# A change to a kernel

A Trainium2 kernel in Tile. Each change is traced through the code before it is run; then its result is given, and at the end why.

## The inputs

From the reference program:

~~~python
D_MODEL = 1024
BATCH = 1
SEQ = 512
DEPTH = 2
N_EVEN = (DEPTH + 1) // 2
N_ODD = DEPTH // 2
EPS = 1e-6
ROPE_THETA = 10000.0
BLOCK = 128
A_HEADS = 8
A_KV_HEADS = 2
A_GROUP = A_HEADS // A_KV_HEADS
A_HEAD_DIM = D_MODEL // 16
A_WINDOW = 128
A_WIDTH = A_HEADS * A_HEAD_DIM
A_KV_WIDTH = A_KV_HEADS * A_HEAD_DIM
B_WIDTH = D_MODEL // 2
POOL_WINDOWS = (2, 4, 8, 16)
B_GROUPS = len(POOL_WINDOWS)
B_GROUP_DIM = B_WIDTH // B_GROUPS
EVEN_IN = A_WIDTH + 2 * A_KV_WIDTH + B_WIDTH
C_HEADS = 8
C_NOPE = 64
C_ROPE = 32
C_VDIM = 64
C_Q_RANK = D_MODEL // 4
C_KV_RANK = D_MODEL // 8
C_WIDTH = C_HEADS * C_VDIM
D_WIDTH = D_MODEL // 2
D_BLOCKS = 8
D_BLOCK_DIM = D_WIDTH // D_BLOCKS
CONV_WIDTH = 4
LRU_C = 8.0
ODD_IN = C_Q_RANK + C_KV_RANK + C_ROPE + 2 * D_WIDTH
D_FF = 4 * D_MODEL
F32 = jnp.float32
DEPTH_2 = 1
PLE_DIM = 256
D_MIX = D_MODEL
HEAD_DIM = 64
RMS_EPS = 1e-6
CONV_W = D_MIX // 4
CONV_K = 3
NSA_HEADS = 6
NSA_KV_HEADS = 2
NSA_GROUP = NSA_HEADS // NSA_KV_HEADS
def setup_inputs(seed=0):
    out = dict(first_inputs(seed))
    for name, value in second_inputs(seed + 1).items():
        if name != "x":
            out[name + "_2"] = value
    return out
def setup_inputs(seed=0):
    import zlib
    import numpy as np
    out = dict(_drawn_inputs(seed))
    spreads = {}
    factors = {'e_norm_mix': 4.451,
     'e_sink': 8.0,
     'e_pool_scale': 4.474,
     'o_norm_mix': 3.407,
     'o_g_cq': 8.0,
     'o_g_ckv': 8.0,
     'o_conv_b': 10.306,
     'o_lru_ba': 64.0,
     'o_lru_bx': 64.0,
     'final_norm': 7.958,
     'conv_b_2': 28.294,
     'norm_mlp': 6.632,
     'norm_mix_2': 5.162,
     'cmp_pe_2': 23.27,
     'p_2': 8.0,
     'w_ple_gate_2': 8.0,
     'w_ple_proj_2': 8.0}
    for name, (base, spread) in spreads.items():
        noise = np.random.default_rng([zlib.crc32(name.encode()), seed]).standard_normal(out[name].shape)
        drawn = base * np.exp(spread * noise) if base else spread * noise
        out[name] = __import__('jax').numpy.asarray(drawn.astype(out[name].dtype))
    for name, factor in factors.items():
        out[name] = (out[name] * factor).astype(out[name].dtype)
    return out
~~~

## The kernel

This version passes the check below. Parts that the changes do not touch are left out, as marked.

~~~python
import math
from contextlib import ExitStack
import numpy as np
import concourse.bass as bass
import concourse.tile as tile
from concourse import mybir
from concourse._compat import with_exitstack
F32 = mybir.dt.float32
F32R = mybir.dt.float32r
BF16 = mybir.dt.bfloat16
AF = mybir.ActivationFunctionType
ALU = mybir.AluOpType
# ... lines 13 to 15 left out
T = 512
D = 1024
# ... lines 18 to 21 left out
_PRM = (
    ("e_norm", 8), ("o_norm", 8), ("n_mlp0", 8), ("n_mlp1", 8), ("n_fin", 8),
    ("n_mix2", 8), ("n_fin2", 8), ("pscale", 4), ("g_cq", 2), ("g_ckv", 1),
    ("cw", 16), ("cb", 4), ("ba", 8), ("bx", 8), ("lam", 8),
# ... lines 26 to 33 left out
_CST = (
    ("ident", 128), ("perm", 128), ("icnt", 64), ("v_cmp", 4),
    ("cos64", 512), ("sin64", 512), ("tqe", 512), ("tqo", 512), ("tk", 512),
# ... lines 37 to 47 left out
def _wadd(name, cols):
    _WT[name] = len(_WN)
    _WN.append((name, cols))
# ... lines 51 to 101 left out
def _layout(inp):
# ... lines 103 to 135 left out
    for d in range(2):
        for t, nm in enumerate(("o_lru_wa", "o_lru_wx")):
            for c in range(4):
                for s in range(2):
                    lru[64 * s:64 * s + 64, c * 4 + d * 2 + t, 64 * s:64 * s + 64] = \
                        f[nm][0, d, 2 * c + s]
    w["lru"] = lru.reshape(P, 2048)
    uq = f["o_w_uq"][0]
    for i in range(2):
        blocks = []
        for hd in range(4 * i, 4 * i + 4):
            nope, rp = ar(96 * hd, 96 * hd + 64), ar(96 * hd + 64, 96 * hd + 96)
            rot = np.roll(rp, -16)
            blocks.append(np.concatenate([rp, rot, nope] if hd % 2 else [nope, rp, rot]))
# ... lines 150 to 190 left out
    put("ba", _vec(f["o_lru_ba"][0]))
    put("bx", _vec(f["o_lru_bx"][0]))
# ... lines 193 to 201 left out
def _constants():
# ... lines 203 to 227 left out
    put("tk", np.concatenate([cs[:64], sn[:64]]))
    ic = np.zeros((4, 2, 8))
    for g, wd in enumerate((2, 4, 8, 16)):
        tt = np.arange(T)
        cnt = np.clip(tt + wd // 2, 0, T) - np.clip(tt - wd // 2, 0, T)
# ... lines 233 to 249 left out
_TUNE = {
    "a": dict(slack=2, gc=0.3, gt=-0.6, gw=-0.5, low=1, lat=0.1, wide=1, mm=4, sc=2, tr=5, av=2, ahead=3,
              streams=3, share=0.1),
    "b": dict(slack=0.5, gc=0.4, gt=0, gw=0, low=4, lat=0.15, wide=2, mm=4, sc=4, tr=4, av=2),
    "c": dict(slack=4, gc=0, gt=-0.4, gw=0.6, low=4, lat=0.1, wide=2, mm=4, sc=4, tr=3, av=2, ahead=7,
              streams=2, share=0, pf=2, rl=3),
    "d": dict(slack=0.5, gc=0.4, gt=0, gw=0, low=4, lat=0.15, wide=2, mm=4, sc=4, tr=4, av=2),
    "e": dict(slack=6, gc=0.4, gt=0, gw=0, low=10, lat=0.1, wide=2, mm=5, sc=2, tr=3, av=3, ahead=4,
              streams=1, share=0.1),
    "f": dict(slack=0.5, gc=0.3, gt=-1, gw=0, low=6, lat=0.1, wide=2, mm=4, sc=3, tr=4, av=3, ahead=6,
              streams=2, share=0, pf=1, rl=3),
}
class _Task:
    def __init__(self, gen, low):
        self.gen, self.low, self.due, self.done = gen, low, 0.0, False
class _Engine:
# ... lines 266 to 269 left out
    def cost(self, name, a, k):
# ... lines 271 to 274 left out
        if self.kind == "S":
            us = 0.06 + n / 1090.0 + (0.09 if "accum_out" in k else 0.0)
            fn = str(a[2]).split(".")[-1]
            tab = {"Exp": "e", "Tanh": "e", "Sigmoid": "s", "Sqrt": "q"}.get(fn)
# ... lines 279 to 303 left out
class _Flow:
# ... lines 305 to 312 left out
    def go(self, gen, low=False):
        t = _Task(gen, low)
        t.due = self.now + 0.1
        self.tasks.append(t)
        return t
    def chains(self):
        self.pump()
        for t in [t for t in self.tasks if not t.low] + [t for t in self.tasks if t.low]:
            if t.due <= self.now and not (t.low and max(e.free for e in self.engines) > self.now + self.low):
                self.last = 0.0
                try:
                    d = next(t.gen)
                    if d == "low":
                        t.low = True
# ... lines 327 to 386 left out
    live = list(gens)
# ... lines 388 to 402 left out
def tile_hybrid(ctx: ExitStack, tc: tile.TileContext, wt, xT, pT, prm_d, cst_d, out):
# ... lines 404 to 408 left out
    go = fl.go
    V, S, G = (_Engine(fl, e, k) for e, k in ((nc.vector, "V"), (nc.scalar, "S"), (nc.gpsimd, "G")))
    fl.engines = (V, S, G)
    cons = ctx.enter_context(tc.tile_pool(name="cons", bufs=1))
# ... lines 413 to 423 left out
    def blk(name="b", dt=F32, n=T):
        return bp.tile([P, TB], dt, tag="b", bufs=NB, name=uid(name))[:, 0:n]
    def small(n, name="s", dt=F32):
        return sp.tile([P, n], dt, tag=f"s{n}", bufs=24, name=uid(name))
    held = dict(mm=0, sc=0, tr=0, av=0)
# ... lines 429 to 435 left out
        return pp.tile([P, T], F32, tag="ps", bufs=8, name=uid(tag))
# ... lines 437 to 444 left out
    def give(tag):
        banks.append(max(fl.now, fl.last) + 0.1)
# ... lines 447 to 472 left out
    def copy(out, src, scale=None):
        n, ps = width(out), src.space == PSUM
        sc = 1.0 if scale is None else scale
        e = first((S, 0.06 + n / 1090.0), *(() if ps else ((G, 0.07 + n * 0.00117 + fl.gc),)))
        if e is S:
            S.activation(out, src, AF.Copy, scale=sc)
        else:
            G.tensor_scalar(out, src, sc, 1.0, op0=ALU.mult, op1=ALU.mult)
    def tt(op, out, a, b, bias=None):
        n = width(out)
        if PSUM in (a.space, b.space):
            e = V
        else:
            e = first((V, 0.07 + n / 960.0), (G, 0.07 + n * 0.00227 + (fl.gt if bias is None else bias)))
        e.tensor_tensor(out, a, b, op=op)
    NRAW, NSPLIT, AHEAD = 4, 4, 3
    units, order = {}, []
    class Unit:
# ... lines 491 to 499 left out
        def load(self):
# ... lines 501 to 507 left out
            self.at.append(wl["dma"] + 2.0)
# ... lines 509 to 538 left out
        def split(self):
# ... lines 540 to 546 left out
            for (c0, c1), t in zip(self.parts, self.at):
# ... lines 548 to 551 left out
                tt(ALU.subtract, self.lo[:, c0:c1], r[:, c0:c1], f(self.hi[:, c0:c1]), fl.gw)
# ... lines 553 to 565 left out
    def plan(*names):
        for nm in names:
            for i in range((_WN[_WT[nm]][1] + 1023) // 1024):
                order.append(unit(nm, i))
    ahead = []
    def keep_ahead(n, *names):
        us = iter([unit(nm, i) for nm in names for i in range((_WN[_WT[nm]][1] + 1023) // 1024)])
        def chain():
            for u in us:
                if u.task is None and u.raw is None:
                    ahead.append(u)
                    yield from u.keep()
        for _ in range(n):
            go(chain(), low=True)
    def pump():
# ... lines 581 to 593 left out
        for i, u in enumerate(order[:AHEAD]):
            if u.kept is not None:
                continue
            if u.task is None and wl["split"] + wl["due"] < NSPLIT and u.raw is not None and u.at[0] <= fl.now \
                    and (i == 0 or max(S.free, V.free) <= fl.now + fl.slack):
# ... lines 599 to 604 left out
        def at(self, c, n, keep=False):
# ... lines 606 to 624 left out
    for c in range(NC):
        x.append(blk("x"))
        (nc.scalar if c == 0 else nc.sync).dma_start(x[c], xT[:, c, :])
        wl["dma"] = max(wl["dma"], fl.now) + 0.73
        x_at.append(wl["dma"] + 2.0)
# ... lines 630 to 642 left out
    def PR(name, i=0, n=1):
        o, w = _PO[name]
        return prm[:, o + i:o + i + n]
# ... lines 646 to 651 left out
    def masks(*names):
        ts = [C(nm, 512) for nm in names]
        yield 18.0
        for nm, t in zip(names, ts):
            o = {"m_lo": 128, "m_d4": 640, "m_d16": 1152}[nm]
# ... lines 657 to 665 left out
        ps = pp.tile([P, T], F32, tag="ps", bufs=8, name="warm")
# ... lines 667 to 669 left out
    S.activation(nhalf[:, 0:1], onec, AF.Copy, scale=-0.5)
    def split_ps(ps, hi, lo, scale=None):
        copy(hi, ps, scale)
        yield
        if scale is None:
            tt(ALU.subtract, lo, ps, f(hi))
        else:
            V.scalar_tensor_tensor(lo, ps, scale, f(hi), op0=ALU.mult, op1=ALU.subtract)
    def split_to(act, ps, scale=None):
        act.hi, act.lo = blk("hi", F32R), blk("lo", F32R)
        yield from split_ps(ps, act.hi, act.lo, scale)
        yield
        act.done = True
    def mm3g(ps, w, b, nk, mv, m=P, bw=P, base=0, cs=slice(0, T), keep=False):
# ... lines 684 to 686 left out
    def mm3(ps, w, c, a, start, stop, m=P, bw=P, cs=slice(0, T), keep=False):
# ... lines 688 to 701 left out
    class SumSq:
# ... lines 703 to 705 left out
        def add(self, src, scale=None):
# ... lines 707 to 709 left out
            if scale is not None:
                S.activation(sq, src, AF.Square, scale=scale)
            elif src.space == PSUM or first((S, 0.53), (G, 1.23)) is S:
                S.activation(sq, src, AF.Square)
# ... lines 714 to 716 left out
            self.parts.append(sq)
            self.n -= 1
        def total(self):
            while self.n or len(self.parts) > 1:
# ... lines 721 to 724 left out
                tt(ALU.add, a, a, b)
                yield
                self.parts.append(a)
# ... lines 728 to 736 left out
    def rstd_c(r, ss, n):
        s = yield from ss.tok()
        v = small(4, "ms")
        V.tensor_scalar(v, s, 1.0 / n, EPS, op0=ALU.mult, op1=ALU.add)
# ... lines 741 to 747 left out
        ps = yield from takec("tr")
# ... lines 749 to 761 left out
    def v_stack(z):
        ps = yield from takec("tr")
# ... lines 764 to 767 left out
        for i in range(2):
# ... lines 769 to 771 left out
            r.append((v, src))
# ... lines 773 to 806 left out
    class Head:
        def __init__(self, passes, rng, masks, v, scale=1.0, nsink=None, sink=None, gate=None):
            self.passes, self.rng, self.masks, self.v = passes, rng, masks, v
            self.scale, self.nsink, self.sink, self.gate = scale, nsink, sink, gate
            self.done = False
            self.join = None
        def expo(self, qbs, ps):
            sc = self.scale
            for qb, o in qbs:
                n = self.pr[qb].shape[1]
                c = self.nm[:, qb:qb + 1]
# ... lines 818 to 824 left out
            for qb, o in qbs:
                n = self.pr[qb].shape[1]
                S.activation(self.pr[qb], ps[:, o:o + n], AF.Exp, bias=self.nm[:, qb:qb + 1], scale=sc,
# ... lines 828 to 830 left out
        def score(self):
            self.nm, self.den = small(4, "nm"), small(4, "den")
            self.pr = [None] * NQ
            tasks = []
            for bn in BINS[self.rng]:
# ... lines 836 to 838 left out
                for qb in bn:
                    k0, k1 = self.rng(qb)
                    self.pr[qb] = t[:, o:o + k1 - k0]
                    qbs.append((qb, o))
                    o += k1 - k0
                for i, (q, k) in enumerate(self.passes):
                    for qb, o in qbs:
                        k0, k1 = self.rng(qb)
                        mm(ps[:, o:o + k1 - k0], q[:, qb * P:(qb + 1) * P], k[:, k0:k1],
                           i == 0 and qb == bn[0], i == len(self.passes) - 1, r_us(k1 - k0))
                    if i == 0:
                        for where, m in self.masks.get(bn, ()):
                            mm(where(ps), identb, m, False, False, r_us(width(m)))
                tasks.append(go(self.expo(qbs, ps)))
                yield
            go(self.join(self, tasks) if self.join is not None else self.finish(tasks))
        def finish(self, tasks):
            yield from waitc(*tasks)
            if self.sink is not None:
                es = small(4, "es")
                S.activation(es, self.nm, AF.Exp, bias=self.sink, scale=1.0)
# ... lines 860 to 946 left out
    def at(i, n=1, step=1):
# ... lines 948 to 960 left out
    def residual(c, ps, then=None, prev=None):
# ... lines 962 to 965 left out
        tt(ALU.add, x[c], x[c], ps)
# ... lines 967 to 987 left out
    def next_norm(gcol, *sums):
        h = acts()
        def then(c):
            go(split_to(h[c], x[c], gcol(c)))
            for ss, sc in sums:
                go(ss.add(x[c], None if sc is None else sc(c)))
# ... lines 994 to 997 left out
    def start(c):
        while fl.now < x_at[c]:
            yield 0.1
        yield from split_to(h[c], x[c], PR("e_norm", c))
    def sums():
        for c in range(NC):
            yield from waitc(h[c])
            go(ss.add(x[c]))
# ... lines 1006 to 1011 left out
    def rope_tables():
        yield from waitc(rb)
        tt(ALU.mult, cosr, cosr, rb.t)
        tt(ALU.mult, sinr, sinr, rb.t)
# ... lines 1016 to 1020 left out
    def first_masks():
        yield from masks("m_lo")
        V.tensor_copy(mb[:, 0:128], ident)
        V.tensor_scalar(nsink, PR("sink", 0, 8), -1.0, None, op0=ALU.mult)
# ... lines 1025 to 1027 left out
    def rope64(ps, then):
        zs = blk("zs")
        S.activation(zs, ps, AF.Copy)
# ... lines 1031 to 1036 left out
        tt(ALU.mult, a, zs, cosr)
# ... lines 1038 to 1040 left out
        tt(ALU.add, a, a, b_)
# ... lines 1042 to 1052 left out
    def kv_blocks():
        w = weights("ein2")
        kps = yield from take("mm")
        ps = yield from take("mm")
# ... lines 1057 to 1061 left out
        def vchain(ps=ps):
# ... lines 1063 to 1067 left out
            v0.append((yield from v_stack(z)))
# ... lines 1069 to 1078 left out
    def pool_chain(g, ps, wpl):
# ... lines 1080 to 1089 left out
        while s < wd:
            nx = blk("us", n=TB)
            n -= s
            tt(ALU.add, nx[:, :n], cur[:, :n], cur[:, s:s + n])
# ... lines 1094 to 1108 left out
        def mul():
            ps2 = yield from take("mm")
            yield from mm3g(ps2, wpl, g, 1, [a])
            def evac():
                yield from split_to(yhl[g], ps2, PR("pscale", g))
                give("mm")
            go(evac())
        fill.insert(0, mul())
    fill = [q_blocks(), pooling(), out_proj("eout", yhl, 0)]
    yz = {}
    def store(hd, base, post=None):
        def done(po):
            i = hd // 2
            if i not in yz:
                yz[i] = [blk("ya"), 0]
            y = yz[i][0]
            yield from combine(po, y[64 * (hd % 2):64 * (hd % 2) + 64])
            yz[i][1] += 1
            if yz[i][1] == 2:
                del yz[i]
                if post is not None:
                    yield from post(i, y)
                yield from split_to(yhl[base + i], y)
        return done
    def job0(hd):
        st = {}
        def score():
            g = hd // 4
            q = qs[hd]
            st["h"] = Head([(q, ks[g][0]), (q, ks[g][1])], band3, band3_masks, lambda kb: v0[0](kb, g),
                           SC64, nsink=nsink[:, hd:hd + 1], sink=PR("sink", hd))
            return st["h"].score()
        return (lambda: hd in qs and 1 in ks and v0 and nmask.done, score,
                lambda: st["h"].apply(done=store(hd, 4)))
    fl.phase("a")
    fl.run(kv_blocks(), None)
    fl.run(attend([job0(i) for i in range(8)], fl.ahead, fl.streams), fill, fl.share)
    ss = SumSq(NC)
    h, then = next_norm(lambda c: PR("n_mlp0", c), (ss, None))
    fill.append(out_proj("eout", yhl, 1, then))
    plan(*[f"m0_{t}_{g}_{i}" for g in range(4) for t in (1, 2) for i in range(4)])
    plan("oin0", "oin1", "lru", "oin4", "oin5", "oin2", "oin3", "ukv0", "uq0", "ukv1", "uq1",
         *[f"oout{i}" for i in range(4)])
    fl.finish(fill)
    def mlp(l, h, rb, then):
        for g in range(4):
            us = acts()
            for i in range(4):
                w = weights(f"m{l}_1_{g}_{i}")
                for b in range(2):
                    ps = yield from take("mm")
                    yield from mm3g(ps, w, b, NC, h)
                    def act(ps=ps, u=us[2 * i + b]):
                        yield from waitc(rb)
                        a = blk("ma")
                        V.scalar_tensor_tensor(a, ps, 0.0, rb.t, op0=ALU.max, op1=ALU.mult)
                        give("mm")
                        yield
                        u.hi, u.lo = blk("uh", F32R), blk("ul", F32R)
                        S.activation(u.hi, a, AF.Square)
                        tt(ALU.mult, a, a, a)
                        yield
                        tt(ALU.subtract, u.lo, a, f(u.hi))
                        yield
                        u.done = True
                    go(act())
            for i in range(4):
                w = weights(f"m{l}_2_{g}_{i}")
                for b in range(2):
                    ps = yield from take("mm")
                    yield from mm3g(ps, w, b, NC, us)
                    go(residual(2 * i + b, ps, then if g == 3 else None))
    xs = [dp.tile([NC, P, T], F32, name=f"xs{i}") for i in range(2)]
    def reload(i):
        def one(c):
            x[c] = blk("x")
            nc.sync.dma_start(x[c], xs[i][c])
            x_at[c] = fl.now + fl.rl
        return one
    r_, rb = rms(ss)
    ss = SumSq(NC)
    h2, then1 = next_norm(lambda c: PR("o_norm", c), (ss, None))
    def then(c):
        nc.sync.dma_start(xs[0][c], x[c])
        yield from then1(c)
# ... lines 1194 to 1200 stand in the diff
        V.tensor_max(sp_e, sp_a, lam)
        yield
        S.activation(sp_e, sp_e, AF.Exp, scale=-1.0)
        yield
        V.tensor_scalar(sp_z, sp_e, 2.0, None, op0=ALU.add)
        yield
        V.reciprocal(sp_z, sp_z)
        yield
        V.tensor_mul(sp_z, sp_z, sp_e)
        yield
        V.tensor_mul(sp_y, sp_z, sp_z)
        V.memset(sp_s, 1.0 / 17.0)
        yield
        for k in (15, 13, 11, 9, 7, 5, 3, 1):
            V.tensor_mul(sp_s, sp_s, sp_y)
            yield
            V.tensor_scalar(sp_s, sp_s, 1.0 / k, None, op0=ALU.add)
            yield
        V.scalar_tensor_tensor(sp_s, sp_s, 2.0, sp_z, op0=ALU.mult, op1=ALU.mult)
        V.tensor_scalar(sp_a, sp_a, 0.0, None, op0=ALU.max)
# ... lines 1221 to 1229 stand in the diff
    fl.phase("b")
    keep_ahead(2, "oin0", "oin1", "lru", "oin4", "oin5", "oin2", "oin3", "ukv0", "uq0", "ukv1", "uq1",
                  *[f"oout{i}" for i in range(4)])
    fl.run(mlp(0, h, rb, then))
    h = h2
    r_t, rb = rms(ss)
    SC96 = 96.0 ** -0.5
    class Latent:
        def __init__(self, n, wname, nb, gname, scale):
            self.nb, self.gname, self.w = nb, gname, weights(wname)
            self.a = acts(nb)
            self.ss = SumSq(nb)
            self.r, self.b = Later(), Later()
            go(self.scales(n, scale))
            go(bcast_c(self.b, self.r))
        def blocks(self):
            for b in range(self.nb):
                ps = yield from take("mm")
                yield from mm3g(ps, self.w, b, NC, h)
                def evac(ps=ps, b=b):
                    t = go(self.ss.add(ps))
                    yield from split_to(self.a[b], ps, PR(self.gname, b))
                    yield from waitc(t)
                    give("mm")
                go(evac())
        def scales(self, n, scale):
            s = yield from self.ss.tok()
            yield from waitc(r_t)
            t = small(4, "lt")
            V.tensor_mul(t, r_t.t, r_t.t)
            V.scalar_tensor_tensor(t, s, 1.0 / n, t, op0=ALU.mult, op1=ALU.mult)
            give("tr")
            V.tensor_scalar(t, t, EPS, None, op0=ALU.add)
            yield
            q = powm(t)
            yield
            V.scalar_tensor_tensor(q, q, scale, r_t.t, op0=ALU.mult, op1=ALU.mult)
            yield 0.2
            self.r.t = q
            self.r.done = True
    tq, tk = (C("tqe"), C("tqo")), C("tk")
    kr, tqr = Later(), Later()
    def latents():
        yield from ckv.blocks()
        ps = yield from take("mm")
        yield from mm3g(ps, ckv.w, 1, NC, h)
        def evac():
            yield from waitc(rb)
            V.tensor_mul(tk, tk, rb.t)
            V.tensor_mul(tk, ps, tk)
            give("mm")
            yield
            t = blk("kr")
            S.activation(t[0:64], tk[64:128], AF.Copy)
            yield
            V.tensor_add(t[0:64], tk[0:64], t[0:64])
            yield
            S.activation(t[64:128], t[0:64], AF.Copy)
            kr.t = t
            yield
            kr.done = True
            yield from waitc(cq.b)
            for i in range(2):
                tt(ALU.mult, tq[i], tq[i], cq.b.t)
            yield
            tqr.done = True
        go(evac())
    qt, kt, vt = {}, {}, {}
    def mla_proj(i):
        wq, wkv = weights(f"uq{i}"), weights(f"ukv{i}")
        def kevac(ps, b):
            yield from waitc(ckv.b, kr)
            zs = [blk("kz"), blk("kz")]
            for j, z in enumerate(zs):
                r, o = slice(64 * j, 64 * j + 64), slice(64 - 64 * j, 128 - 64 * j)
                copy(z[o], kr.t[o])
                V.tensor_mul(z[r], ps[r], ckv.b.t[r])
            give("mm")
            yield
            for j, z in enumerate(zs):
                a = _Act()
                yield from split_to(a, z)
                kt[2 * b + j] = a.hi, a.lo
        def qevac(ps, hd):
            yield from waitc(tqr)
            z = blk("qz")
            V.tensor_mul(z, ps, tq[hd % 2])
            give("mm")
            yield
            a = _Act()
            yield from split_to(a, z)
            qt[hd] = a.hi, a.lo
        def vevac(ps, b):
            yield from waitc(ckv.b)
            z = blk("vz")
            V.tensor_mul(z, ps, ckv.b.t)
            give("mm")
            yield
            vt[b] = yield from v_stack(z)
        for b in range(2):
            ps = yield from take("mm")
            yield from mm3g(ps, wkv, b, 1, ckv.a)
            go(kevac(ps, 2 * i + b))
            for j in range(2):
                ps = yield from take("mm")
                yield from mm3g(ps, wq, 2 * b + j, 2, cq.a)
                go(qevac(ps, 4 * i + 2 * b + j))
            ps = yield from take("mm")
            yield from mm3g(ps, wkv, 2 + b, 1, ckv.a)
            go(vevac(ps, 2 * i + b))
    xcs, gelu = [Later() for _ in range(4)], [Later() for _ in range(4)]
    def xr_blocks(i):
        w = weights(f"oin{i}")
        for b in range(2):
            ps = yield from take("mm")
            yield from mm3g(ps, w, b, NC, h)
            def evac(ps=ps, c=2 * i + b):
                yield from waitc(rb)
                xp = blk("xp", n=TB)
                G.memset(xp[:, 0:2], 0.0)
                G.memset(xp[:, T + 2:T + 3], 0.0)
                V.tensor_mul(xp[:, 2:T + 2], ps, rb.t)
                give("mm")
                yield
                xc = blk("xc")
                S.activation(xc, xp[:, 0:T], AF.Identity, bias=PR("cb", c), scale=PR("cw", c))
                yield
                for j in range(1, 4):
                    V.scalar_tensor_tensor(xc, xp[:, j:j + T], PR("cw", 4 * j + c), xc,
                                           op0=ALU.mult, op1=ALU.add)
                yield
                a = _Act()
                yield from split_to(a, xc)
                xcs[c].t = (xc, a)
                xcs[c].done = True
            go(evac())
    def xg_blocks(i):
        w = weights(f"oin{2 + i}")
        for b in range(2):
            ps = yield from take("mm")
            yield from mm3g(ps, w, b, NC, h)
            def evac(ps=ps, c=2 * i + b):
                yield from waitc(rb)
                z, t = blk("gz"), blk("gt")
                V.tensor_mul(z, ps, rb.t)
                give("mm")
                yield "low"
                S.activation(t, z, AF.Square, scale=math.sqrt(0.044715))
                yield
                V.scalar_tensor_tensor(t, t, 1.0, z, op0=ALU.add, op1=ALU.mult)
                yield
                S.activation(t, t, AF.Tanh, scale=math.sqrt(2.0 / math.pi))
                yield
                V.scalar_tensor_tensor(z, t, 1.0, z, op0=ALU.add, op1=ALU.mult)
                yield
                gelu[c].t = z
                gelu[c].done = True
# ... lines 1387 to 1427 stand in the diff
        yield
        def state(c):
            hs = []
            for d in range(2):
                b, ig, a = gates[c, d, 0], gates[c, d, 1], la[c, d]
                tt(ALU.mult, b, b, ig)
                if d == 0:
                    V.tensor_tensor_scan(ig, a, b, 0.0, ALU.mult, ALU.add)
                else:
                    V.tensor_tensor_scan(ig[:, ::-1], a[:, ::-1], b[:, ::-1], 0.0, ALU.mult, ALU.add)
                hs.append(ig)
                yield
            tt(ALU.add, hs[0], hs[0], hs[1])
# ... lines 1441 to 1447 stand in the diff
            go(state(c), low=True)
            yield
    def job1(hd):
        st = {}
        def score():
            (qh, ql), (kh, kl) = qt[hd], kt[hd]
            st["h"] = Head([(qh, kh), (ql, kh), (qh, kl)], full, {},
                           lambda kb: vt[hd // 2](kb, hd % 2))
            return st["h"].score()
        return (lambda: hd in qt and hd in kt and hd // 2 in vt, score,
                lambda: st["h"].apply(done=store(hd, 4)))
    yhl = acts()
    cq = Latent(256, "oin4", 2, "g_cq", SC96)
    ckv = Latent(128, "oin5", 1, "g_ckv", 1.0)
    fl.phase("c")
    fl.run(_chain(xr_blocks(0), xr_blocks(1), lru(), cq.blocks(), latents(), xg_blocks(0), xg_blocks(1)))
    fill.extend([mla_proj(1), out_proj("oout", yhl, 0, first=reload(0))])
    fl.run(mla_proj(0), fill, 0.0)
    fl.run(attend([job1(i) for i in range(8)], fl.ahead, fl.streams), fill, fl.share)
    ss = SumSq(NC)
    h, then = next_norm(lambda c: PR("n_mlp1", c), (ss, None))
    fill.append(out_proj("oout", yhl, 1, then))
    plan(*[f"m1_{t}_{g}_{i}" for g in range(4) for t in (1, 2) for i in range(4)])
    plan(*[f"tin{i}" for i in range(16)], "tout0", "tout1", "proj", "tout2", "tout3",
         *[f"gate{i}" for i in range(4)])
    fl.finish(fill)
    g12 = cons.tile([P, 8], F32, name="g12")
    V.tensor_mul(g12, PR("n_fin", 0, 8), PR("n_mix2", 0, 8))
    r_, rb = rms(ss)
    sa, sb = SumSq(NC), SumSq(NC)
    h2, then = next_norm(lambda c: g12[:, c:c + 1], (sa, None), (sb, lambda c: PR("n_fin", c)))
    fl.phase("d")
    keep_ahead(3, *[f"tin{i}" for i in range(16)], *[f"tout{i}" for i in range(4)], "proj",
               *[f"gate{i}" for i in range(4)])
    fl.run(mlp(1, h, rb, then))
    h = h2
    r1, r1b, r2, rb = Later(), Later(), Later(), Later()
    go(rstd_c(r1, sa, D))
    def second_norm():
        s = yield from sb.tok()
        yield from waitc(r1)
        t4 = small(4, "t4")
        V.tensor_mul(t4, r1.t, r1.t)
        V.scalar_tensor_tensor(t4, s, 1.0 / D, t4, op0=ALU.mult, op1=ALU.mult)
        give("tr")
        V.tensor_scalar(t4, t4, EPS, None, op0=ALU.add)
        yield
        q = powm(t4)
        yield
        V.tensor_mul(q, q, r1.t)
        yield 0.2
        r2.t = q
        r2.done = True
    go(second_norm())
    go(bcast_c(rb, r2))
    go(bcast_c(r1b, r1))
    def spill():
        yield from waitc(r1b)
        for c in range(NC):
            t = blk("xr")
            V.scalar_tensor_tensor(t, x[c], PR("n_fin", c), r1b.t, op0=ALU.mult, op1=ALU.mult)
            nc.sync.dma_start(xs[1][c], t)
            yield
    go(spill())
    t_at = {nm: i for i, (nm, _) in enumerate(_T_BLOCKS)}
    def block(name):
        i = t_at[name]
        ps = yield from take("mm")
        yield from mm3g(ps, weights(f"tin{i // 2}"), i % 2, NC, h)
        return ps
    def zevac(ps, scale=None):
        yield from waitc(rb)
        z = blk("z")
        if scale is None:
            V.tensor_mul(z, ps, rb.t)
        else:
            V.scalar_tensor_tensor(z, ps, scale, rb.t, op0=ALU.mult, op1=ALU.mult)
        give("mm")
        yield
        return z
    env = {"nq": {}, "dq": {}, "dk": {}, "dv": {}, "ks": {}, "kw": {}}
    def evac_to(ps, then, scale=None):
        def chain():
            z = yield from zevac(ps, scale)
# ... lines 1532 to 1547 left out
    def gate_weights():
# ... lines 1549 to 1557 left out
        tt(ALU.subtract, w[:, :, 32:64], raw, f(w[:, :, 0:32]))
# ... lines 1559 to 1562 left out
    def gates():
        yield from wait(wgate)
        ps = yield from take("mm")
# ... lines 1566 to 1569 left out
        def chain():
# ... lines 1571 to 1579 left out
            S.activation(gt.rearrange("p j b -> p b j"), pt[:, 0:72].rearrange("p (b j) -> p b j", j=18), AF.Sigmoid)
# ... lines 1581 to 1584 left out
    def nsa_first():
        for nm, then in (("ks", lambda z: k_stacks(z, env["ks"])), ("vs", set_v("vs")),
                         ("kw", lambda z: k_stacks(z, env["kw"])), ("vw", set_v("vw"))):
            ps = yield from block(nm)
            evac_to(ps, then)
        yield from gates()
        yield from nsa_q(0)
        for nm in ("kc", "vc"):
            ps = yield from block(nm)
            evac_to(ps, set_z(nm))
    def nsa_q(i):
        ps = yield from block(f"nq{i}")
        evac_to(ps, lambda z: q_stacks(z, env["nq"], 2 * i), SC64)
    def compress():
        w2 = blk("w2", n=256)
        nc.sync.dma_start(w2, wt[_WT["cmp2"], :, 0:256])
        pe = PR("pe", 0, 64).rearrange("p (k a c) -> p k a c", k=2, a=2)
        hid = []
        for kv, nm in ((0, "kc"), (1, "vc")):
            w1 = []
            for i in range(2):
                w1.append(blk("w1"))
                c = 1024 * kv + 512 * i
                nc.sync.dma_start(w1[i], wt[_WT["cmp1"], :, c:c + 512])
            while nm not in env:
                yield
            src = env[nm]
            hs = blk("hs")
            ps = yield from take("tr")
            fgs = []
            def unfold():
                for half in range(2):
                    fg = blk("ft")[:, 0:496].rearrange("p (c g n) -> p c g n", c=8, g=2)
                    fgs.append(fg)
# ... lines 1619 to 1634 left out
            def act(ps=ps, hs=hs):
                S.activation(hs[0:64, 0:62], ps[0:64, 0:62], AF.Sigmoid)
                yield
                V.tensor_mul(hs[0:64, 0:62], hs[0:64, 0:62], ps[0:64, 0:62])
                give("tr")
                yield
            hid.append((hs, go(act())))
# ... lines 1642 to 1644 left out
        ps = yield from take("tr")
        ps2 = yield from take("tr")
        for g in range(2):
            hg = slice(31 * g, 31 * g + 31)
# ... lines 1649 to 1651 left out
        def parts():
# ... lines 1653 to 1656 left out
            S.activation(vcm[0:31, :, 0, :], vv, AF.Copy)
            S.activation(kch, kz3, AF.Copy)
# ... lines 1659 to 1668 left out
    def silus():
        ts = []
        zs = {}
        for n in zn:
# ... lines 1673 to 1676 left out
            ts.append(evac_to(ps, keep))
        yield from wait(*ts)
        def sig():
            ss_ = {}
            for n in zn:
                ss_[n] = blk("sz")
                S.activation(ss_[n], zs[n], AF.Sigmoid)
            for n in zn:
                yield
                tt(ALU.mult, ss_[n], ss_[n], zs[n])
# ... lines 1687 to 1689 left out
    def conv(c):
        ps = yield from block(f"ac{c}")
        evac_to(ps, set_z(f"ac{c}"))
        ps = yield from block(f"ah{c}")
        evac_to(ps, set_z(f"ah{c}"))
        ps = yield from block(f"ab{c}")
        evac_to(ps, set_z(f"ab{c}"))
        def chain():
# ... lines 1698 to 1701 left out
            tt(ALU.mult, xp[:, 2:T + 2], env[f"ac{c}"], env[f"ah{c}"])
            tt(ALU.mult, env[f"ab{c}"], env[f"ab{c}"], env[f"az{c}"])
            yield
            y = blk("cv")
            S.activation(y, xp[:, 0:T], AF.Identity, bias=PR("cb2", c), scale=PR("cw2", c))
            yield
            for j in (1, 2):
                V.scalar_tensor_tensor(y, xp[:, j:j + T], PR("cw2", 2 * j + c), y,
                                       op0=ALU.mult, op1=ALU.add)
            tt(ALU.mult, y, y, env[f"ab{c}"])
# ... lines 1712 to 1727 left out
    def cmp_probs(g):
        ps = yield from take("sc")
# ... lines 1730 to 1740 left out
        def chain():
# ... lines 1742 to 1748 left out
            S.activation(p3, p3, AF.Exp)
# ... lines 1750 to 1757 left out
            tt(ALU.mult, p3, p3, dn.unsqueeze(2).to_broadcast([P, 12, 32]))
# ... lines 1759 to 1761 left out
    def nsa_jobs(hd):
# ... lines 1763 to 1791 left out
        def gate_z(i, y):
            while f"nz{i}" not in env:
                yield 0.2
            tt(ALU.mult, y, y, env[f"nz{i}"])
# ... lines 1796 to 1801 left out
    def dil_jobs(hh):
        heads = [None] * 3
        tasks, joined = [], []
        def join(hd_, ts):
            tasks.extend(ts)
            joined.append(hd_)
# ... lines 1808 to 1810 left out
        def weights3():
            yield from waitc(*tasks)
            mn, tot = small(4, "mn"), small(4, "tot")
            V.tensor_tensor(mn, heads[0].nm, heads[1].nm, op=ALU.min)
            V.tensor_tensor(mn, mn, heads[2].nm, op=ALU.min)
            e = [small(4, "eg") for _ in range(3)]
            for g in range(3):
                V.tensor_sub(e[g], mn, heads[g].nm)
            yield
            for g in range(3):
                S.activation(e[g], e[g], AF.Exp)
# ... lines 1822 to 1835 left out
        def job(g):
# ... lines 1837 to 1843 left out
            def done(po):
# ... lines 1845 to 1849 left out
                if yd[g][1] == 2:
                    tt(ALU.mult, y, y, env[f"dz{g}"])
# ... lines 1852 to 1857 left out
    def ple_proj():
# ... lines 1859 to 1864 left out
        for b in range(8):
            ps = yield from take("mm")
            yield from mm3g(ps, wj, b, 2, pl)
            def evac(ps=ps, b=b):
                pj[b].t = blk("pj")
                copy(pj[b].t, ps)
                give("mm")
                yield
                pj[b].done = True
            go(evac())
# ... lines 1875 to 1878 left out
    def gate_blocks():
        for i in range(3):
            w = weights(f"gate{i}")
            for b in range(2):
# ... lines 1883 to 1885 left out
                def evac(ps=ps, c=c):
                    s = blk("sg")
                    S.activation(s, ps, AF.Sigmoid)
                    give("mm")
                    yield
                    yield from waitc(pj[c])
                    tt(ALU.mult, s, s, pj[c].t)
                    tt(ALU.add, x[c], x[c], s)
                    yield
                    yield from sf.add(x[c])
                    z = blk("xg")
                    copy(z, x[c], PR("n_fin2", c))
                    yield
                    for t in range(2):
                        xg[NC * t + c].t = z
                        xg[NC * t + c].done = True
                go(evac())
        w = weights("gate3")
        last = [blk("xg"), blk("xg")]
        for t in range(2):
            cs = slice(256 * t, 256 * t + 256)
            sq, r = [Later(), Later()], Later()
            tasks.append(go(last_rstd(cs, sq, r)))
            for j in range(2):
                for b in range(2):
                    if t == 0 or j == 0:
                        tasks.append(go(outputs(t, b, j, r, ("sc", "av")[t])))
            if t == 1:
                for b in range(2):
                    tasks.append(go(outputs(t, b, 1, r, "mm")))
# ... lines 1916 to 1920 left out
    def last_evac(ps, c, cs, sq, z, zl):
        s = blk("sg")[:, 0:256]
        S.activation(s, ps[:, 0:256], AF.Sigmoid)
# ... lines 1924 to 1930 left out
        S.activation(sq.t, x[c][:, cs], AF.Square)
        V.tensor_scalar(z[:, cs], x[c][:, cs], PR("n_fin2", c), None, op0=ALU.mult)
# ... lines 1933 to 1936 left out
    def last_rstd(cs, sq, r):
# ... lines 1938 to 1941 left out
        ps = yield from takec("tr")
# ... lines 1943 to 1949 left out
        V.tensor_scalar(v[:, 0:2], ps[:, 0:2], 1.0 / D, EPS, op0=ALU.mult, op1=ALU.add)
# ... lines 1951 to 1956 left out
    def outputs(t, b, j, r, tag):
        yield from waitc(dense)
        ps = yield from takec(tag)
# ... lines 1960 to 1966 left out
        if first((S, 0.53), (V, 0.6)) is S:
            S.activation(o, ps, AF.Copy, scale=r.t[:, b:b + 1])
# ... lines 1969 to 1986 left out
    fill.append(out_proj("tout", yhl, 1, then))
# ... lines 1988 to 1990 left out
    while not all(t.done for t in tasks):
        fl.idle()
_INS = ("wt", "xT", "pT", "prm", "cst")
def kernel(**inputs):
# ... lines 1995 to 2000 left out
    for name in _INS:
        a = np.ascontiguousarray(lay[name])
        arrays[f"in_{name}_dram"] = a
        args.append(nc.dram_tensor(f"in_{name}_dram", a.shape, mybir.dt.from_np(a.dtype),
                                   kind="ExternalInput").ap())
    args.append(nc.dram_tensor("out_0_dram", (T, D), F32, kind="ExternalOutput").ap())
# ... lines 2007 to 2010 left out
~~~

## The check

Each version is built for the chip and then run in the instruction-level simulator with its race detector on. The run must end, and the outputs must be finite and agree with the reference within bounds. A version can fail by a data race, a semaphore race, a deadlock, NaN or inf, wrong values, a read of memory that it has not written, or a refusal by the build. The simulator fills memory that was never written with NaN and refuses most reads of bytes that still belong to an earlier tile. Tile gives a tile its slot at its first write; tiles of one tag take their slots in the order in which the code first writes them, while other ready work may be reordered; a deadlock over slots is found when the kernel is built.

## Change 1, to the kernel above

~~~diff
--- before.py
+++ after.py
@@ -1194,7 +1194,7 @@
     lam = PR("lam", 0, 8)
     s1 = lambda nm: cons.tile([P, 8], F32, name=nm)
     sp_a, sp_e, sp_z, sp_y, sp_s = (s1(f"sp{i}") for i in range(5))
-    sp8, nsp8, nsp16 = s1("sp8"), s1("nsp8"), s1("nsp16")
+    sp4, nsp4, nsp8, hba, hbx = (s1(nm) for nm in ("sp4", "nsp4", "nsp8", "hba", "hbx"))
     def softplus():
         V.tensor_scalar(sp_a, lam, -1.0, None, op0=ALU.mult)
         yield
@@ -1221,9 +1221,11 @@
         yield
         V.tensor_add(sp_s, sp_s, sp_a)
         yield
-        V.tensor_scalar(sp8, sp_s, 8.0, None, op0=ALU.mult)
+        V.tensor_scalar(sp4, sp_s, 4.0, None, op0=ALU.mult)
+        V.tensor_scalar(nsp4, sp_s, -4.0, None, op0=ALU.mult)
         V.tensor_scalar(nsp8, sp_s, -8.0, None, op0=ALU.mult)
-        V.tensor_scalar(nsp16, sp_s, -16.0, None, op0=ALU.mult)
+        V.tensor_scalar(hba, PR("ba", 0, 8), 0.5, None, op0=ALU.mult)
+        V.tensor_scalar(hbx, PR("bx", 0, 8), 0.5, None, op0=ALU.mult)
         yield
     go(softplus())
     go(masks("m_d4", "m_d16"))
@@ -1387,41 +1389,40 @@
             go(evac())
     def lru():
         wlru = weights("lru")
-        gates, ts = {}, []
+        gates, la, tk = {}, {}, []
         for c in range(4):
             yield from wait(xcs[c])
             for d in range(2):
-                for t, bn in ((0, "ba"), (1, "bx")):
+                ts = []
+                for t, hb in ((0, hba), (1, hbx)):
                     ps = yield from take("mm")
                     yield from mm3g(ps, wlru, c * 4 + d * 2 + t, 1, [xcs[c].t[1]])
-                    def evac(ps=ps, k=(c, d, t), b=PR(bn, 4 * d + c)):
+                    def evac(ps=ps, k=(c, d, t), b=hb[:, 4 * d + c:4 * d + c + 1]):
                         gates[k] = blk("sg")
-                        S.activation(gates[k], ps, AF.Sigmoid, bias=b)
+                        S.activation(gates[k], ps, AF.Tanh, bias=b, scale=0.5)
                         give("mm")
                         yield
                     ts.append(go(evac()))
-        go(lru_chain(gates, ts), low=True)
-    def lru_chain(gates, ts):
+                tk.append(go(decay(c, d, ts, gates, la)))
+        go(lru_chain(gates, la, tk), low=True)
+    def decay(c, d, ts, gates, la):
         yield from waitc(*ts)
-        la = {}
+        yield "low"
+        r = gates[c, d, 0]
+        la[c, d], th = blk("la"), blk("lt")
+        a = la[c, d]
+        i = slice(4 * d + c, 4 * d + c + 1)
+        S.activation(a, r, AF.Exp, scale=nsp4[:, i], bias=nsp4[:, i])
+        S.activation(th, r, AF.Tanh, scale=sp4[:, i], bias=sp4[:, i])
+        yield
+        V.scalar_tensor_tensor(gates[c, d, 1], gates[c, d, 1], 1.0, xcs[c].t[0], op0=ALU.add, op1=ALU.mult)
+        yield
+        S.activation(r, r, AF.Exp, scale=nsp8[:, i], bias=nsp8[:, i])
+        yield
+        V.scalar_tensor_tensor(r, r, 1.0, th, op0=ALU.add, op1=ALU.mult)
+        yield
+    def lru_chain(gates, la, tk):
         keys = [(c, d) for c in range(4) for d in range(2)]
-        def decay(c, d):
-            r = gates[c, d, 0]
-            la[c, d], th = blk("la"), blk("lt")
-            a = la[c, d]
-            S.activation(a, r, AF.Exp, scale=nsp8[:, 4 * d + c:4 * d + c + 1])
-            S.activation(th, r, AF.Tanh, scale=sp8[:, 4 * d + c:4 * d + c + 1])
-            yield
-            tt(ALU.mult, gates[c, d, 1], gates[c, d, 1], xcs[c].t[0])
-            yield
-            S.activation(r, r, AF.Exp, scale=nsp16[:, 4 * d + c:4 * d + c + 1])
-            yield
-            V.scalar_tensor_tensor(r, r, 1.0, th, op0=ALU.add, op1=ALU.mult)
-            yield
-        tk = []
-        for k in keys:
-            tk.append(go(decay(*k), low=True))
-            yield
         yield from waitc(*tk)
         for k in keys:
             S.activation(gates[k + (0,)], gates[k + (0,)], AF.Sqrt)
@@ -1441,7 +1442,7 @@
             yield
             yield from waitc(gelu[c])
             y = blk("ly")
-            V.scalar_tensor_tensor(y, hs[0], 0.5, gelu[c].t, op0=ALU.mult, op1=ALU.mult)
+            V.scalar_tensor_tensor(y, hs[0], 0.25, gelu[c].t, op0=ALU.mult, op1=ALU.mult)
             yield
             yield from split_to(yhl[c], y)
         for c in range(4):
~~~

### Trace

1. The diff, hunk by hunk.
- Hunk 1: `sp8`, `nsp16` go; `sp4`, `nsp4`, `hba`, `hbx` come, each `[P, 8]` fp32 in `cons`; `nsp8` stays.
- Hunk 2: `softplus` writes 4s, -4s, -8s (s = `sp_s`), and half of `ba` and `bx` into `hba`, `hbx`.
- Hunk 3: the gates become `Tanh(0.5*ps + hb)`; `decay` moves out of `lru_chain` and is started per (c, d) inside `lru`; its activations gain pointer biases; the `tt` multiply becomes a VectorE `scalar_tensor_tensor`. Tags touched: "b" (`sg`, `la`, `lt`) and "ps" through `take("mm")`.
- Hunk 4: the factor in `y` goes from 0.5 to 0.25.

2. Slots of the new constants. The pool is `tc.tile_pool(name="cons", bufs=1)` and `s1` calls `cons.tile([P, 8], F32, name=nm)` without a tag. Does the generator expression put the five tiles under one tag with one slot? The passing line `sp_a, ... = (s1(f"sp{i}") for i in range(5))` has the same form. There `sp_z`, `sp_y`, `sp_s`, `sp_a` are live together (`V.tensor_mul(sp_s, sp_s, sp_y)`, then `sp_z`, then `sp_a`), which one slot could not serve. So the slot follows `name`, and the five names differ. No printed line uses these names elsewhere in `cons`. Growth is two tiles of 32 bytes per partition.

3. Who writes before the first read. All five are written at the end of `softplus`, started by `go(softplus())` before `fl.run(mlp(0, h, rb, then))`. Is `hba` traced as written before `evac` reads it in phase "c"? `softplus` is not low and has about 27 yields. The MLP between them issues 4 × 16 = 64 matmul groups, and `chains` advances a non-low task whenever `t.due <= self.now`. The new first read comes later still, after `xr_blocks(0)`, `xr_blocks(1)` and `wait(xcs[0])`. The body of `fl.run` is left out. On the printed lines the writes precede the reads in the trace, and Tile adds the VectorE to ScalarE wait. Removed names: `sp8` and `nsp16` were read only in the old `decay`, which is deleted.

4. Indices. `ba`, `bx`, `lam` are 8 wide in `_PRM`. `PR("ba", 0, 8)` is the whole field. `4 * d + c` is 0 for (0,0), 4 for (0,1), 6 for (2,1), 7 for (3,1); the slice 7:8 fits in 8 columns, and matches the old `PR(bn, 4 * d + c)`. The pairing `(0, hba), (1, hbx)` keeps `(0, "ba"), (1, "bx")`. The weight block `c * 4 + d * 2 + t` is unchanged, 0 to 15.

5. Gate arithmetic. The Trainium skill, ScalarE: Activation LUTs, gives an activation as func(scale·in + bias). The new gate is u = tanh(0.5·ps + 0.5·b) = tanh(z/2), and sigmoid(z) = (1+u)/2 = r.
- `a`: old exp(-8s·r); new exp(-4s·u - 4s) = exp(-8s(1+u)/2). Equal.
- `th`: old tanh(8s·r); new tanh(4s·u + 4s). Equal.
- `r`: old exp(-16s·r); new exp(-8s·u - 8s). Equal.
- `(r + 1) * th` and the `Sqrt` are untouched.
- Input gate: `(gates[c, d, 1] + 1.0) * xcs[c].t[0]` is 2·sigmoid·xc, twice the old value.
- `b = b * ig` doubles; the scan h = a·h + b starts from 0.0 and is linear in b, so both directions and their sum double. 0.25 · 2 = 0.5 restores the old `y`.

6. NaN under the `Sqrt`? The argument is (exp + 1)·tanh(4s·u + 4s). With u ≥ -1 and s ≥ 0, the product 4s·u rounds to no less than -4s, so the sum is ≥ 0, fused or not. If u saturates at -1, then th = 0, sqrt(0) = 0, a = 1, all finite. The exponents are ≤ 0 and cannot overflow.

7. Precision. Near u = -1, fp32 spacing is about 6e-8, so r has an absolute error near 3e-8 where the sigmoid had a relative one. In `a` the error is 8s·3e-8. In sqrt(16s·r) the worst case is r near 3e-8: sqrt(16s·3e-8) ≈ 7e-4·sqrt(s), against multipliers of order 0.1 to 1 on unsaturated elements. That needs z below about -17; at z = -8, r ≈ 3e-4 and the relative error is 1e-4 on an already small term. The size of the drawn biases and the bounds are not printed. The effect is confined to strongly saturated channels.

8. Operand legality. `scale` and `bias` are both `[128, 1]` fp32 SBUF pointers, here the same column; the same ScalarE page allows per-partition pointers for each. The gate reads PSUM on ScalarE with an immediate scale and writes SBUF. The new `scalar_tensor_tensor` has two SBUF inputs from `blk`, both starting at partition 0, an immediate scalar, and no PSUM operand.

9. Task order in `decay`. `ts = []` is fresh per d and passed by value of the call. `waitc(*ts)` ends after both `evac` have traced their `Tanh`, so `gates[c, d, 0]` and `gates[c, d, 1]` exist. In-place order on `r`: read into `a`, read into `th`, then overwritten by the `Exp`; Tile tracks that write after read. `yield "low"` is handled by `if d == "low": t.low = True`. `lru_chain` waits on all eight `tk` before the `Sqrt` loop, and `la[c, d]` is set by then. The removed block's only waits, `waitc(*ts)` and `waitc(*tk)`, both reappear. The `tk` here is local to `lru` and does not touch the rope table `tk`.

10. PSUM. Each `take("mm")` still has one `give("mm")` after one ScalarE read; `decay` touches no bank.

11. Slots of tag "b". The allocations are the same 16 `sg`, 8 `la`, 8 `lt`. Do earlier `la` writes exhaust the tag? For (0,0): two `sg`, then `la`, `lt`; `lt` is free after its last multiply. At (3,1) the live set is 16 `sg`, up to 8 `la`, some `lt`, the old peak, reached earlier. Against that, `xc` of column c is last read in `decay` and is now released earlier. In the old code the same 24 tiles were live during `cq.blocks()`, `latents()` and `xg_blocks`, beside all eight `h` pairs, since `lru_chain` started there. `NB` is defined in lines left out, so no total can be formed; the printed lines show no higher count.

12. Weighing. Steps 4 and 5 give identical mathematics; steps 3, 9 and 10 leave every read behind its write. No fault is certain. Possible ones, in order: a slot deadlock on tag "b" from the shifted order, then rounding at saturated gates. The riskiest new access is the read of `gates[c, d, 0]` in the early `decay`, closed by `yield from waitc(*ts)`. The version is expected to pass.

Verdict before the run: it passes the check (chance of passing: 85 in 100).

### Result

The version deadlocked.

~~~text
DeadlockException: Deadlock detected!
Tile sp4_1745 (needed by I-2029, InstTensorScalarPtr from kernel.py::302) is waiting for a slot of tag 'sp4' (without tag= or offset=, a tile's tag is its name) of pool 'cons' (bufs=1); all of that tag's slots are held by sp4_1744.
If the tiles on a line above must be live at the same time, raise bufs= for their tag or give some of them another tag.
  line 2008, in kernel: with _tile.TileContext(nc) as tc:
~~~

## Trying a fix

The message names tag 'sp4' of pool 'cons' (bufs=1): sp4_1745, needed by I-2029, waits for the slot held by sp4_1744. `s1` passes no tag, so a tile's tag is its name. `s1(f"sp{i}") for i in range(5)` names its tiles sp0 to sp4, and the fifth is `sp_s`. The changed next line starts with `s1("sp4")`, the same tag. The consecutive numbers 1744 and 1745 fit `sp_s` and the new `sp4`. The first write of `sp4`, `V.tensor_scalar(sp4, sp_s, 4.0, ...)`, reads `sp_s`, as do the `nsp4` and `nsp8` lines after it, so the slot cannot be freed first. Step 2 compared only the five new names. The repair can supply a separate tag; a new name string at the changed line suffices, while bufs=2 on the pool would widen the whole pool. The other four names match no printed one.

~~~diff
--- before.py
+++ after.py
@@ -1195,5 +1195,5 @@
     s1 = lambda nm: cons.tile([P, 8], F32, name=nm)
     sp_a, sp_e, sp_z, sp_y, sp_s = (s1(f"sp{i}") for i in range(5))
-    sp4, nsp4, nsp8, hba, hbx = (s1(nm) for nm in ("sp4", "nsp4", "nsp8", "hba", "hbx"))
+    sp4, nsp4, nsp8, hba, hbx = (s1(nm) for nm in ("psp4", "nsp4", "nsp8", "hba", "hbx"))
     def softplus():
         V.tensor_scalar(sp_a, lam, -1.0, None, op0=ALU.mult)
~~~

With the name "psp4" the new tile has its own slot, so `sp_s` can stay live through the last reads in `softplus`. Space grows by one tile of 8 fp32 values, 32 bytes per partition. A left-out line could use the same name, which is unlikely. The first fault may have hidden a slot deadlock on tag "b" from the earlier `decay`, or a bound missed at saturated gates; both remain possible but weigh less than the recounted equal arithmetic and tile counts. Chance of passing: 86 in 100.

The patched version passed the check.

The run confirms that a free name for the new tile ends the slot deadlock, and that the rest of the change then builds and stays within the bounds. It ran in the simulator, not on a chip. The patch cures the fault for the check and gives up no part of the change. No run tested the other hunks alone. Renaming the range that names `sp_s`, or passing a `tag=`, would serve as well.

## Why change 1 failed

The message itself states the deciding rule: without `tag=` or `offset=`, a tile's tag is its name, so equal names in a `bufs=1` SBUF pool such as `cons`, with no `bufs=` of their own, share one slot. Such a slot passes on only after the last reader of its present tile, and here the next tile's first write is one of those readers, which no order of instructions can satisfy. Before the change, the names `sp8`, `nsp8` and `nsp16` lay outside `sp0` to `sp4`.

On a chip. The build stops while the instructions are being ordered, so no program exists and nothing reaches a chip.

The trace in hindsight. Step 2 went wrong. It derived the right rule, "the slot follows `name`", then went on to say "No printed line uses these names elsewhere in `cons`." That is false. So the step did not compare only the five new names, as the section on the fix says; it also made a claim about the other printed names, and that claim was wrong. The step read the line above by its Python variables `sp_a` to `sp_s` and never expanded `f"sp{i}"` over `range(5)`, although it quoted that line. Hunk 2 then shows one instruction reading `sp_s` while first writing `sp4`.

Step 3's claim that the writes precede the reads holds in trace order but did not decide the case. Step 12's "No fault is certain" is false, and the slot deadlock that it ranked first was on tag "b", which the message does not name. Its "riskiest new access", the read of `gates[c, d, 0]`, was the wrong one, and so was the expected pass. The patched version keeps hunk 3 and passed, so neither a deadlock on tag "b" nor rounding beyond the bounds showed in it. That run also agrees with the arithmetic of step 5, though no hunk was run alone.

To carry over. When a change adds untagged tiles to a `bufs=1` pool, expand every generated name in that pool, such as `f"sp{i}"`, into its literal strings and compare them, and any `tag=` strings there, with the new names. In an SBUF pool such as `cons`, two tiles of one tag that pass no `bufs=` of their own then share one slot, and an instruction that reads the earlier tile while first writing the later one deadlocks at build.
